# A change to a kernel

A Trainium2 kernel in raw Bass. Each change is traced through the code before it is run; then its result is given, and at the end why.

## The inputs

From the reference program:

~~~python
D_MODEL = 1024
BATCH = 1
SEQ = 512
DEPTH = 1
DEC_BATCH = 1
DEC_SEQ = 64
PAST_LEN = 512
CHUNK = 64
N_META = 16
RET_HEADS = 4
RET_DK = 64
RET_DV = 128
SWA_HEADS = 8
SWA_KV_HEADS = 2
SWA_HD = 64
WINDOW = 128
ROPE_THETA = 10000.0
N_GROUPS = 4
EXPERTS_PER_GROUP = 8
N_EXPERTS = N_GROUPS * EXPERTS_PER_GROUP
TOP_K_IN_GROUP = 2
EXPERT_FF = 256
EPS = 1e-6
NEG_INF = -1e30
RET_Q = RET_HEADS * RET_DK
RET_V = RET_HEADS * RET_DV
SWA_Q = SWA_HEADS * SWA_HD
SWA_KV = SWA_KV_HEADS * SWA_HD
MIX_WIDTH = RET_V + SWA_Q
IN_WIDTH = 2 * RET_Q + 2 * RET_V + SWA_Q + 2 * SWA_KV
SPLIT_POINTS = (RET_Q, 2 * RET_Q, 2 * RET_Q + RET_V, 2 * RET_Q + 2 * RET_V,
                2 * RET_Q + 2 * RET_V + SWA_Q, 2 * RET_Q + 2 * RET_V + SWA_Q + SWA_KV)
kernel_name = "hymba_retention_swa_hmoe_stream_step"
_drawn_inputs = setup_inputs
def setup_inputs(seed: int = 0) -> dict:
    key = jax.random.key(seed)
    ks = jax.random.split(key, 20)
    def nrm(k, shape, scale):
        return jax.random.normal(k, shape, jnp.float32) * scale
    return {
        "x_prompt": nrm(ks[0], (BATCH, SEQ, D_MODEL), 1.0),
        "x_sample": nrm(ks[1], (DEC_BATCH, DEC_SEQ, D_MODEL), 1.0),
        "cache_ret_state": nrm(ks[2], (DEPTH, DEC_BATCH, RET_HEADS, RET_DK, RET_DV), 0.1),
        "cache_swa_k": nrm(ks[3], (DEPTH, DEC_BATCH, WINDOW, SWA_KV_HEADS, SWA_HD), 1.0),
        "cache_swa_v": nrm(ks[4], (DEPTH, DEC_BATCH, WINDOW, SWA_KV_HEADS, SWA_HD), 1.0),
        "meta_tokens": nrm(ks[5], (N_META, D_MODEL), 1.0),
        "norm1_g": 1.0 + nrm(ks[6], (DEPTH, D_MODEL), 0.01),
        "w_in": nrm(ks[7], (DEPTH, D_MODEL, IN_WIDTH), D_MODEL ** -0.5),
        "q_norm_g": 1.0 + nrm(ks[8], (DEPTH, SWA_HD), 0.01),
        "k_norm_g": 1.0 + nrm(ks[9], (DEPTH, SWA_HD), 0.01),
        "ret_norm_g": 1.0 + nrm(ks[10], (DEPTH, RET_V), 0.01),
        "attn_sinks": nrm(ks[11], (DEPTH, SWA_HEADS), 0.5),
        "w_out": nrm(ks[12], (DEPTH, MIX_WIDTH, D_MODEL), MIX_WIDTH ** -0.5),
        "norm2_g": 1.0 + nrm(ks[13], (DEPTH, D_MODEL), 0.01),
        "w_group": nrm(ks[14], (DEPTH, D_MODEL, N_GROUPS), D_MODEL ** -0.5),
        "w_expert": nrm(ks[15], (DEPTH, D_MODEL, N_EXPERTS), D_MODEL ** -0.5),
        "w_gate": nrm(ks[16], (DEPTH, N_EXPERTS, D_MODEL, EXPERT_FF), D_MODEL ** -0.5),
        "w_up": nrm(ks[17], (DEPTH, N_EXPERTS, D_MODEL, EXPERT_FF), D_MODEL ** -0.5),
        "w_down": nrm(ks[18], (DEPTH, N_EXPERTS, EXPERT_FF, D_MODEL), EXPERT_FF ** -0.5),
    }
def setup_inputs(seed=0):
    import zlib
    import numpy as np
    out = dict(_drawn_inputs(seed))
    spreads = {}
    factors = {'norm1_g': 3.028,
     'q_norm_g': 8.0,
     'k_norm_g': 5.223,
     'ret_norm_g': 2.754,
     'attn_sinks': 8.0,
     'norm2_g': 3.124}
    for name, (base, spread) in spreads.items():
        noise = np.random.default_rng([zlib.crc32(name.encode()), seed]).standard_normal(out[name].shape)
        drawn = base * np.exp(spread * noise) if base else spread * noise
        out[name] = __import__('jax').numpy.asarray(drawn.astype(out[name].dtype))
    for name, factor in factors.items():
        out[name] = (out[name] * factor).astype(out[name].dtype)
    return out
~~~

## The kernel

This version passes the check below. Parts that the changes do not touch are left out, as marked.

~~~python
from contextlib import ExitStack
import numpy as np
import concourse.bass as bass
from concourse import mybir
ALU = mybir.AluOpType
ACT = mybir.ActivationFunctionType
F32 = mybir.dt.float32
F32R = mybir.dt.float32r
I32 = mybir.dt.int32
AX_X = mybir.AxisListType.X
P = 128
D = 1024
KD = D // P
SEQ, DEC, NMETA = 512, 64, 16
T_TOK = SEQ + DEC
T_ALL = T_TOK + NMETA
NT = 5
TAIL = 4
CH = 64
PAST = 512
RH, RDK, RDV = 4, 64, 128
QH, HD = 8, 64
# ... lines 23 to 26 left out
T_BOTH = T_TOK + DEC
NG, EPG = 4, 8
NE = NG * EPG
NPAIR = NE // 2
FF = 256
# ... lines 32 to 34 left out
LAST = NPAIR - 1
# ... lines 36 to 38 left out
CAP = 64
LEVELS = T_TOK // CAP
PER_LEVEL = 7
EPS = 1e-6
NEG = -1e30
# ... lines 44 to 49 left out
OUT_K = [4, 5, 6, 7, 0, 1, 2, 3]
ORDER = [TAIL, 0, 1, 2, 3]
UNITS = [(t, g, hh) for t in ORDER for hh in range(2) for g in range(2)]
RUNITS = [(t, par) for t in ORDER for par in range(2)]
# ... lines 54 to 59 stand in the diff
ENTRY = {e: i for i, e in enumerate(ENTRIES)}
def job_of(c, t):
    return NT * c + ORDER.index(t)
def halves():
# ... lines 64 to 71 left out
def plan():
    lots = halves()
    at = {x: n for n, x in enumerate(lots)}
    before = [[] for _ in range(len(lots) + 8)]
    after = [[] for _ in range(len(lots) + 8)]
# ... lines 77 to 141 left out
    for m in reversed(range(len(RUNITS))):
        after[r0 + late[m]].insert(len(after[r0 + late[m]]) if m in (1, 3, 5, 6, 7) else 0, ("rm", m))
    after[r0 + len(RUNITS) + 1].append(("states_out",))
    for n in range(2):
        for i, t in enumerate(ORDER):
            s = done(OUT0 + n, t)
# ... lines 148 to 153 stand in the diff
        if s < len(lots):
            order.append(("job",) + lots[s])
        order += after[s] + behind[s]
    free, held, steps = list(range(SIDES)), {}, []
    aside = {}
# ... lines 159 to 165 stand in the diff
        bank = held.get(key)
        if x[0:2] == ("job", SKV) and x[2] in ORDER[2:]:
            if x[2] not in aside:
                aside[x[2]] = free.pop(0)
# ... lines 170 to 181 left out
def hi_cols(t):
    lo = P * t + (DEC if t == TAIL else 0)
# ... lines 184 to 188 left out
def constants():
    p = np.arange(P)
    at, cols = {}, []
    def put(name, a):
        a = np.asarray(a, np.float32).reshape(P, -1)
        lo = sum(c.shape[1] for c in cols)
        at[name] = (lo, lo + a.shape[1])
# ... lines 196 to 200 left out
    put("slots", np.tile(p // CAP * CAP + 8 * turn + np.where(turn % 2, 7 - engine, engine) + 1, (P, 1)))
# ... lines 202 to 207 left out
    half = HD // 2
# ... lines 209 to 211 left out
    put("cos", np.concatenate([cos, cos], -1).transpose(1, 0, 2))
    put("sin", np.concatenate([-sin, sin], -1).transpose(1, 0, 2))
    gamma = 1.0 - 2.0 ** (-5.0 - np.arange(RH))
    step = np.stack([p, np.where(p < DEC, p, p - DEC)], 0)[..., None] + 1.0
    q_scale = gamma ** step
    k_scale = gamma ** -step * RDK ** -0.5
# ... lines 218 to 224 stand in the diff
    put("zeros", np.zeros((P, D)))
    return np.ascontiguousarray(np.concatenate(cols, 1)), at
def root_steps(eng, step, x, tmp, out=None):
    u, y, a = tmp[:, 0], tmp[:, 1], tmp[:, 2]
    step(eng.tensor_scalar(y.bitcast(I32), x.bitcast(I32), -0.5, float(0x5F1FFFF9), ALU.mult, ALU.add))
# ... lines 230 to 240 left out
def stream_step(nc, consts, x_prompt, x_sample, cache_ret_state, cache_swa_k, cache_swa_v,
# ... lines 242 to 245 left out
    _, at = constants()
# ... lines 247 to 255 left out
    with ExitStack() as ctx:
        def sb(name, shape, dt=F32):
            return ctx.enter_context(nc.sbuf_tensor(name, shape, dt))
# ... lines 259 to 261 left out
        def const(name, rows=P):
            return cst[0:rows, at[name][0]:at[name][1]]
        ident, iota, slots = const("ident"), const("iota"), const("slots")
# ... lines 265 to 268 left out
        with nc.sbuf_tensor("x_units", [P, 2, KD * FF], F32):
            with nc.sbuf_tensor("x_row", [P, 1, D], F32) as x_row:
                pass
        with nc.sbuf_tensor("x_sb", [P, NT, D], F32) as x_sb:
            pass
        with nc.sbuf_tensor("w_moe_x", [P, 2, KD * FF], F32) as w_moe_x:
# ... lines 275 to 287 left out
        small = sb("small", [P, 160])
        counting = sb("counting", [P, 2, P], F32R)
        soft = sb("soft", [P, DEEP, 16])
        neg_sinks = sb("neg_sinks", [P, QH // 2])
        ssq2 = sb("ssq2", [P, 2, NT])
        rstd2 = sb("rstd2", [P, NT])
        ms = sb("ms", [P, NT * QH])
# ... lines 295 to 307 left out
        def sba(name, shape, dt=F32):
# ... lines 309 to 341 left out
        with nc.sbuf_tensor("w_raw", [P, RING, 512], F32) as w_raw:
# ... lines 343 to 351 left out
        logits = sb("logits", [P, NT, NG + NE])
        r4 = sb("r4", [P, NT, NG])
        r4b = sb("r4b", [P, NT, NG])
        oh_g = sb("oh_g", [P, NT, NG])
        with nc.sbuf_tensor("w_router", [P, KD, NG + NE], F32) as w_router:
            pass
        glu_b = sb("glu_b", [P, FF])
        sb("to_slots", [P, 80])
        with nc.sbuf_tensor("units_ahead_oh", [P, OH_UNIT, KD * FF], F32):
            with nc.sbuf_tensor("oh_last", [P, 2, NT, P], F32R) as oh_last:
                pass
        w_moe_a = sb("w_moe_a", [P, UNITS_A, KD * FF])
        with nc.sbuf_tensor("units_ahead", [P, FIN_UNIT - UNITS_A, KD * FF], F32):
            with nc.sbuf_tensor("y_last", [P, 2, 2, D], F32R) as y_last:
                pass
        w_moe_b = sb("w_moe_b", [P, UNITS_B, KD * FF])
        rows = sb("rows", [P, 2, D])
        with nc.sbuf_tensor("row_oh", [P, 2 * NT, P], F32R) as row_oh:
            pass
# ... lines 371 to 376 stand in the diff
            return 2 * m + e if p == 0 else gu_unit(p, e) + m
        def xg(p):
            b = p % XROWS
            return rows[:, b, :] if b < 2 else x_row[:, 0, :] if b == 2 else y_sb[:, b - 3, :]
        over_rows = rows[:, 1, :]
        rides, rides_l = ssq_qk[:, 0:NPAIR], ssq_qk[:, NPAIR:2 * NPAIR]
        def units(i, n):
            i %= NUNIT
# ... lines 385 to 394 stand in the diff
        cand = sb("cand", [P, NT, EPG])
        oh = sb("oh", [P, 2, NT, NE])
        pair_wr = const("cos").rearrange("p (j c) -> p j c", c=2 * NPAIR)
        rank_k, row_k, row_l = small[:, 60:70], small[:, 70:80], small[:, 80:90]
        lvl_a, lvl_b, level0 = small[:, 130:140], small[:, 140:150], small[:, 150:151]
        pair_dst = sb("pair_dst", [P, 2 * NT, 2 * NPAIR], F32R)
# ... lines 401 to 414 left out
        banks = ctx.enter_context(nc.psum_tensor("banks", [P, 8, 512], F32))
        acc2, sideA = banks[:, 0:2, :], banks[:, 2:8, :]
        acc, side = banks[:, 0:NT, :], banks[:, NT:8, :]
        side3 = side[:, 2, :]
        found = acc[:, NT - 1, :]
# ... lines 420 to 427 left out
        half_used = sem("half_used")
# ... lines 429 to 438 left out
        x2_add = sem("x2_add")
# ... lines 440 to 445 left out
        dve_step = sem("dve_step")
# ... lines 447 to 481 left out
        sq2 = sem("sq2")
        rstd2_rdy = sem("rstd2_rdy")
        ms2_rdy = sem("ms2_rdy")
        hn_out = sem("hn_out")
        rows_clear = sem("rows_clear")
        hT_ps = sem("hT_ps")
        hT_ev = sem("hT_ev")
        lg_ps = sem("lg_ps")
        lg_ev = sem("lg_ev")
        r_exp = sem("r_exp")
        r_expd = sem("r_expd")
        m_ready = sem("m_ready")
        rank_ps = sem("rank_ps")
        oh_ready = sem("oh_ready")
        idx_ps = sem("idx_ps")
# ... lines 497 to 557 left out
        nth = {}
# ... lines 559 to 586 left out
        def _(sp):
# ... lines 588 to 639 left out
            sp.wait_ge(half_used, OUT1)
# ... lines 641 to 643 left out
            sp.wait_ge(acc_done, NJ)
# ... lines 645 to 649 left out
            sp.wait_ge(sq2, 2 * NT)
# ... lines 651 to 697 left out
            for t in range(NT):
# ... lines 699 to 701 left out
                else:
                    sp.dma_start(ys, y_tok(t, 0)[0:DEC, :]).then_inc(fin_out, 16)
            sp.wait_ge(fin_out, 16 * NT)
        @block.gpsimd
        def _(pool):
            def alone():
                pool.sem_inc(pool_pass, 1)
# ... lines 709 to 715 left out
            def step(ins):
                ins.then_inc(root_step, 1)
                steps[0] += 1
                pool.wait_ge(root_step, steps[0])
            def low(e, b):
# ... lines 721 to 724 left out
                pool.wait_ge(hi_done, nth["hi", e])
                nc.gpsimd.tensor_tensor(w_lo[:, s, :], w_raw[:, s, :], w_hi[:, s, :].bitcast(F32), ALU.subtract
                                        ).then_inc(split, 1)
            def factors(c, t, b):
# ... lines 729 to 732 left out
                pool.wait_ge(raw_sq_used, nth["sums", c, t])
                step(nc.gpsimd.tensor_scalar(ms[:, 0:n], ssq_qk[:, cols], 1.0 / HD, EPS, ALU.mult, ALU.add))
                root_steps(nc.gpsimd, step, ms[:, 0:n], root[:, :, 0:n], rstd_qk[:, cols])
                pool.sem_inc(qk_root, 1)
            def ret_root(m, b):
# ... lines 738 to 743 left out
                pool.sem_inc(root_ready, 1)
            does = {"lo": low, "root": factors, "ro": ret_root, "small_in": small_in}
            for kind, *args in STEPS:
# ... lines 747 to 753 stand in the diff
            y2 = root_steps(nc.gpsimd, step, ms[:, 0:NT], root[:, :, 0:NT])
            nc.gpsimd.tensor_copy(rstd2[:, :], y2).then_inc(rstd2_rdy, 1)
            def gather(p):
# ... lines 757 to 786 left out
            with pool.If(n_most > CAP):
# ... lines 788 to 790 left out
                with pool.Fori(1, LEVELS) as lv:
                    pool.wait_ge(L_idx, lv)
                    alone()
                    with pool.Fori(0, NPAIR) as p:
# ... lines 795 to 809 left out
                                                bounds_check=2 * T_TOK - 1, oob_is_err=False).then_inc(L_out, 16)
                        pool.wait_ge(L_out, it * 16 + 16)
                        pool.sem_inc(L_done, 1)
# ... lines 813 to 819 stand in the diff
            busy = {b: [] for b in range(SIDES)}
            def take(b):
                for s, n in busy[b]:
                    pe.wait_ge(s, n)
            def xT(t, half, b):
# ... lines 825 to 830 left out
                xv = x_sb[0:R, t, :].rearrange("p (q k) -> p k q", k=KD)
                take(b)
                for j in range(4):
# ... lines 834 to 839 stand in the diff
                out = c >= OUT0
                R = out_rows(t) if out else rows_of(t)
                width = CHUNKS[c][1] if not out else 512
# ... lines 843 to 855 left out
                if c == OUT0:
                    if half == 0:
                        pe.wait_ge(o_hi, 4 * i + 4)
                        pe.wait_ge(o_lo, 4 * i + 4)
                    else:
# ... lines 861 to 866 stand in the diff
                    cols = slice(256 * (kk % 2), 256 * (kk % 2) + 256) if c == SKV else slice(0, 512)
                    wh, wl = w_hi[:, e % RING, cols], w_lo[:, e % RING, cols]
                    if not out:
                        a_hi, a_lo = xT_hi[half][:, kk % 4, :], xT_lo[half][:, kk % 4, :]
# ... lines 871 to 886 left out
                elif i == NT - 1 and SKV < c:
                    l.then_inc(half_used, 1)
            def kT(t, b):
                R = rows_of(t)
                take(b)
                pe.wait_ge(posted, nth["post", SKV, TAIL if t == TAIL else 0])
# ... lines 893 to 898 left out
            def qT(t, b):
                R = out_rows(t)
                take(b)
                pe.wait_ge(posted, nth["post", SQ, t])
# ... lines 903 to 910 left out
            def rT_(t, b):
                R = rows_of(t)
                take(b)
                pe.wait_ge(posted, nth["post", RQK, t])
# ... lines 915 to 920 left out
            def score(i, b):
# ... lines 922 to 926 left out
                pe.wait_ge(qT_ev, nth["qT", t])
# ... lines 928 to 953 left out
            def value(i, b):
# ... lines 955 to 961 left out
                for c2 in range(2 if t < TAIL else 1):
                    if t == TAIL:
                        lots = [(cache_v[:, gc], 0, P), (sv[0:n, t, gc], 1, n)]
                    else:
                        before = v_shift[:, t, gc] if c2 else (sv[:, t - 1, gc] if t else None)
# ... lines 967 to 981 left out
            def meta_state(par, b):
                take(b)
                pe.wait_ge(acc_free, job_of(RV, TAIL) + 1)
                pe.wait_ge(posted, nth["post", RQK, TAIL])
# ... lines 986 to 990 left out
            def ret_scores(m, b):
# ... lines 992 to 998 left out
                pe.wait_ge(rT_ev, nth["rT", t])
# ... lines 1000 to 1051 left out
            def ret_T(m, b):
# ... lines 1053 to 1061 left out
            def hid_T(n, t, b):
# ... lines 1063 to 1065 left out
                for j in range(4):
                    lo = 512 * n + P * j
# ... lines 1068 to 1070 left out
            def logit(n, t, b):
# ... lines 1072 to 1080 left out
                busy[b] = [(lg_ev, nth["logit", n, t])]
            does = {"xT": xT, "job": job, "kT": kT, "qT": qT, "rT": rT_, "score": score, "pT": probs_T,
                    "value": value, "meta_state": meta_state, "ra": ret_scores, "ro": ret_out, "rm": ret_T,
                    "hT": hid_T, "logit": logit}
# ... lines 1085 to 1108 stand in the diff
                gv = of.rearrange("p (q k) -> p k q", k=KD)
                for k in range(KD):
                    l = nc.tensor.transpose(into[:, k // 4, (k % 4) * P:(k % 4) * P + P], gv[:, k, :], ident)
                return l
# ... lines 1113 to 1174 left out
            find_rows(32, pair_wr, row_oh.bitcast(F32)).then_inc(wr_ps, 1)
# ... lines 1176 to 1267 left out
        def _(act):
            af = nc.scalar.activation
            steps = [0]
            def step(ins):
                ins.then_inc(act_step, 1)
                steps[0] += 1
                act.wait_ge(act_step, steps[0])
# ... lines 1275 to 1290 left out
            def row_square(t, b):
# ... lines 1292 to 1298 left out
                af(rqk[0:R, 0:2, :].rearrange("p a n -> p (a n)"), x_sb[0:R, t, :], ACT.Square,
                   accum_out=ssq[0:R, t:t + 1]).then_inc(sq_done, 1)
# ... lines 1301 to 1338 left out
            def gate_of(t, b):
# ... lines 1340 to 1342 left out
                if both_parts(RG, t):
                    act.wait_ge(raw_sq_used, 2 * NT)
                    af(tail_lo[0:DEC, :], acc2[DEC:2 * DEC, j % 2, :], ACT.Copy, scale=r1_up).then_inc(fold_lo, 1)
                    return
                af(gate[0:R, t, :], acc2[0:R, j % 2, :], ACT.Sigmoid, scale=rstd1[0:R, t:t + 1]).then_inc(gate_z, 1)
            def gate_sum(t, b):
                act.wait_ge(fold_sum, 1)
                af(tail_lo[0:DEC, :], gate[0:DEC, t, :], ACT.Sigmoid).then_inc(gate_z, 1)
# ... lines 1351 to 1369 left out
            def kT(t, b):
                R = rows_of(t)
                act.wait_ge(k_ps, nth["kT", t])
                if t == TAIL:
                    nc.scalar.copy(skT[:, CACHE0:CACHE0 + P], sideA[:, b, P:2 * P])
                nc.scalar.copy(skT[:, P * t:P * t + R], sideA[:, b, 0:R]).then_inc(kT_ev, 1)
            def rT_(t, b):
                R = rows_of(t)
                act.wait_ge(r_ps, nth["rT", t])
# ... lines 1379 to 1381 left out
                nc.scalar.copy(rT[:, i % 2, :, 0:R],
                               sideA[:, b, :].rearrange("p (j n) -> p j n", j=4)[:, :, 0:R]).then_inc(rT_ev, 1)
            def row_factors(t, b):
                act.wait_ge(qk_root, nth["root", SQ, t])
# ... lines 1386 to 1412 left out
            def value(i, b):
# ... lines 1414 to 1416 left out
                nc.scalar.copy(mix_hi[:, 2 * g + hh, P * t:P * t + R], sideA[:, b, 0:R]).then_inc(o_hi, 1)
            def ret_out(m, b):
# ... lines 1419 to 1424 left out
                af(squares[0:R, m % DEEP, :], sideA[0:R, b, 2 * P:], ACT.Square).then_inc(ro_sq, 1)
            def ret_T(m, b):
# ... lines 1427 to 1436 left out
            def square(n, t, b):
                R = out_rows(t)
                act.wait_ge(*evicted(job_of(OUT0 + n, t)))
                act.wait_ge(ssq_clear, 2)
                if nth["square", n, t] > 1:
                    act.wait_ge(sq2, nth["square", n, t] - 1)
# ... lines 1443 to 1449 stand in the diff
                    "states_out": states_out, "square": square}
            for kind, *args in STEPS:
                if kind in does:
# ... lines 1453 to 1455 left out
            af(small[:, 20:25], small[:, 25:30], ACT.Exp).then_inc(r_expd, 1)
            af(small[:, 155:156], ident[:, 0:1], ACT.Sigmoid)
            def pair_exp(p):
                of = wr[:, 0, p:p + 1] if p < LAST else small[:, 157:158]
# ... lines 1460 to 1462 left out
                af(glu_a[:, :], acc[:, p % 2, 0:FF], ACT.Sigmoid, scale=of).then_inc(e_exp, 1)
# ... lines 1464 to 1475 left out
            with act.If(n_most > CAP):
                act.wait_ge(y_out[0], YOUT[0])
                act.wait_ge(y_out[1], YOUT[1])
                act.sem_inc(L_ye, 1)
                act.sem_inc(L_done, 1)
# ... lines 1481 to 1490 left out
        def _(dve):
            tt = nc.vector.tensor_tensor
            ts = nc.vector.tensor_scalar
            stt = nc.vector.scalar_tensor_tensor
            red = nc.vector.tensor_reduce
            steps = [0]
            def step(ins):
                ins.then_inc(dve_step, 1)
                steps[0] += 1
                dve.wait_ge(dve_step, steps[0])
            step(nc.vector.memset(ssq[:, :], 1.0))
            dve.sem_inc(ssq_clear, 1)
            step(nc.vector.memset(ssq_qk[:, :], 1.0))
            step(nc.vector.memset(ssq2[:, :, :], 1.0))
            dve.sem_inc(ssq_clear, 1)
            def lows_done(n):
                return n if n < 8 else n + 2
            def xT_low(n):
# ... lines 1509 to 1511 left out
                tt(xT_lo[half][:, :, P * t:P * t + R], part[:, half, :, 0:R],
                   xT_hi[half][:, :, hi_cols(t)].bitcast(F32), ALU.subtract).then_inc(xt_lo, 1)
# ... lines 1514 to 1527 left out
            def rows_factor(b):
# ... lines 1529 to 1531 left out
                dve.sem_inc(rstd_ready, 1)
                nc.vector.tensor_copy(r1_up, rstd1[0:DEC, TAIL:TAIL + 1]).then_inc(rstd_ready, 1)
            def tables(a, b):
# ... lines 1535 to 1545 left out
                table, by = (rope_gk, 1.0) if a else (rope_gq, HD ** -0.5)
# ... lines 1547 to 1552 left out
            def counts(b):
                lo = at["before"][0]
# ... lines 1555 to 1679 left out
            def value(i, b):
# ... lines 1681 to 1683 left out
                tok = slice(P * t, P * t + R)
                lo = mix_lo[:, 2 * g + hh, tok] if t < TAIL else mix_hi[:, 2 * g + hh, T_TOK:T_BOTH]
                tt(lo, sideA[:, b, 0:R], mix_hi[:, 2 * g + hh, tok].bitcast(F32), ALU.subtract).then_inc(o_lo, 1)
# ... lines 1687 to 1694 left out
            def ret_scores(m, b):
# ... lines 1696 to 1699 left out
                tt(ret_aT[0:R, m % DEEP, :, 0:R], sideA[0:R, b, 0:2 * P].rearrange("p (j n) -> p j n", j=2)[:, :, 0:R],
                   causal[0:R, 0:R].unsqueeze(1).to_broadcast([R, 2, R]), ALU.mult).then_inc(ra_ev, 1)
            def ret_out(m, b):
# ... lines 1703 to 1709 left out
                tmp = h_b[hs, 0:2 * RDV].rearrange("p (i v) -> p i v", i=2)
# ... lines 1711 to 1716 left out
                ts(ms_r[0:R, q, :], ssq[0:R, 0:2], 1.0 / RDV, EPS, ALU.mult, ALU.add).then_inc(ms_ready, 1)
            def gate_of(t, b):
                R = rows_of(t)
                j = job_of(RG, t)
                if both_parts(RG, t):
                    dve.wait_ge(fold_lo, 2)
                    stt(out=gate[0:DEC, t, :], in0=acc2[0:DEC, j % 2, :], scalar=rstd1[0:DEC, t:t + 1],
                        in1=tail_lo[0:DEC, :], op0=ALU.mult, op1=ALU.add).then_inc(fold_sum, 1)
                    return
                dve.wait_ge(gate_z, ORDER.index(t) + 1)
                stt(out=gate[0:R, t, :], in0=acc2[0:R, j % 2, :], scalar=rstd1[0:R, t:t + 1], in1=gate[0:R, t, :],
                    op0=ALU.mult, op1=ALU.mult).then_inc(gate_ev, 1)
            def gate_sum(t, b):
                dve.wait_ge(gate_z, 1)
                tt(gate[0:DEC, t, :], gate[0:DEC, t, :], tail_lo[0:DEC, :], ALU.mult).then_inc(gate_ev, 1)
            def ret_norm(m, b):
# ... lines 1733 to 1735 left out
                dve.wait_ge(gate_ev, ORDER.index(t) + 1)
# ... lines 1737 to 1746 left out
            def ret_T(m, b):
# ... lines 1748 to 1753 left out
                tt(part_r[:, q, :, 0:R], sideA[:, b, 0:2 * P].rearrange("p (j n) -> p j n", j=2)[:, :, 0:R],
                   retgT[:, par:4:2].unsqueeze(2).to_broadcast([P, 2, R]), ALU.mult).then_inc(rm_part, 1)
                dve.wait_ge(rm_hi, m + 1)
                dst = (slice(None), slice(par, 4, 2), slice(P * t, P * t + R))
                lo = xT_lo_a[dst] if t < TAIL else xT_hi_a[:, par:4:2, T_TOK:T_BOTH]
                tt(lo, part_r[:, q, :, 0:R], xT_hi_a[dst].bitcast(F32), ALU.subtract).then_inc(rm_lo, 1)
            def evict(c, t, b):
# ... lines 1761 to 1776 left out
                l.then_inc(x2_add, 1)
            def hid_T(n, t, b):
# ... lines 1779 to 1783 left out
                tt(hnT[:, q % DEEP, :, 0:R], sideA[:, b, :].rearrange("p (j n) -> p j n", j=4)[:, :, 0:R],
                   g2_both[:, 1, 4 * n:4 * n + 4].unsqueeze(2).to_broadcast([P, 4, R]), ALU.mult
                   ).then_inc(hT_ev, 1)
            def logit(n, t, b):
                R = out_rows(t)
# ... lines 1789 to 1845 stand in the diff
            step(tt(o2_sum, o2[:, :, :, 0], o2[:, :, :, 1], ALU.add))
# ... lines 1847 to 1867 stand in the diff
                return ts(idx[:, :], found[:, 0:2 * NPAIR], FAR, None, ALU.add)
            def to_wr():
                return nc.vector.tensor_copy(wr[:, :, :].rearrange("p c a -> p (c a)"), found[:, 32:32 + 2 * NPAIR])
            dve.wait_ge(idx_ps, 1)
# ... lines 1872 to 1875 left out
            def rows_in(p, at=side):
# ... lines 1877 to 1880 left out
                tt(xgT[:, u], at[:, 0:2, :].rearrange("p b (j n) -> p (b j) n", j=4),
                   g2T.unsqueeze(2).to_broadcast([P, KD, P]), ALU.mult).then_inc(xg_ev, 1)
# ... lines 1883 to 1885 left out
            dve.sem_inc(r_exp, 1)
# ... lines 1887 to 1897 left out
            dve.sem_inc(wr_ready, 1)
# ... lines 1899 to 1901 left out
            dve.sem_inc(slots_ready, 1)
# ... lines 1903 to 1916 left out
            def act_in(p):
# ... lines 1918 to 1920 left out
                of = wr[:, :, p] if p < LAST else small[:, 157:159]
                glu_steps(p % 2, p, [of[:, c:c + 1] for c in range(2)]).then_inc(e_act, 1)
# ... lines 1923 to 1931 left out
            dve.sem_inc(wr_ev, 1)
            dve.wait_ge(xg_half, 1)
            for half in range(2):
# ... lines 1935 to 1937 left out
                tt(xgT[:, 0, ks], side[:, half, :].rearrange("p (j n) -> p j n", j=4),
                   g2T[:, ks].unsqueeze(2).to_broadcast([P, 4, P]), ALU.mult).then_inc(xg_ev if half else xg_half_ev, 1)
# ... lines 1940 to 1961 left out
            def lows(q):
                of = xg(LAST - 1 + q)
# ... lines 1964 to 1979 left out
            with dve.If(n_most > CAP):
                for u in range(2):
                    dve.wait_ge(y_out[u], YOUT[u])
                with dve.Fori(1, LEVELS) as lv:
# ... lines 1984 to 1992 left out
                    dve.sem_inc(L_oh, 1)
# ... lines 1994 to 1998 left out
                    with dve.Fori(0, NPAIR) as p:
                        it = (lv - 1) * NPAIR + p
                        dve.wait_ge(L_xt, it + 2)
                        tt(xgT[:, 0], side[:, 0:2, :].rearrange("p b (j n) -> p (b j) n", j=4),
                           g2T.unsqueeze(2).to_broadcast([P, KD, P]), ALU.mult).then_inc(L_xe, 1)
# ... lines 2004 to 2022 left out
            lows(1)
            sums_in(0)
            sums_in(1)
# ... lines 2026 to 2032 stand in the diff
        "w_in", "q_norm_g", "k_norm_g", "ret_norm_g", "attn_sinks", "w_out", "norm2_g", "w_group",
        "w_gate", "w_up", "w_down"]
_OUTS = [(1, SEQ, D), (1, DEC, D), (1, 1, RH, RDK, RDV), (1, 1, WINDOW, 2, HD), (1, 1, WINDOW, 2, HD),
         (1, 1, RH, RDK, RDV), (1, 1, WINDOW, 2, HD), (1, 1, WINDOW, 2, HD)]
def kernel(**inputs):
# ... lines 2038 to 2042 left out
    table, _ = constants()
    arrays, args = {"in_consts_dram": table}, []
    args.append(nc.dram_tensor("in_consts_dram", table.shape, _mybir.dt.float32, kind="ExternalInput").ap())
    for name in _INS:
# ... lines 2047 to 2055 left out
        args.append(nc.dram_tensor(f"in_{name}_dram", a.shape, _mybir.dt.from_np(a.dtype), kind="ExternalInput").ap())
    for i, shape in enumerate(_OUTS):
        args.append(nc.dram_tensor(f"out_{i}_dram", shape, _mybir.dt.float32, kind="ExternalOutput").ap())
# ... lines 2059 to 2061 left out
~~~

## The check

Each version is built for the chip and then run in the instruction-level simulator with its race detector on. The run must end, and the outputs must be finite and agree with the reference within bounds. A version can fail by a data race, a semaphore race, a deadlock, NaN or inf, wrong values, a read of memory that it has not written, or a refusal by the build. The simulator fills memory that was never written with NaN and refuses most reads of bytes that still belong to an earlier tile.

## Change 1, to the kernel above

~~~diff
--- before.py
+++ after.py
@@ -54,6 +54,8 @@
 OUT0 = len(CHUNKS)
 OUT1 = OUT0 + 1
 NJ = NT * (OUT0 + 2)
+AHEAD = 3
+RANK_BANK = 5
 SIDES = 6
 DEEP = 3
 ENTRIES = [(SKV, q) for q in range(4)] + [(c, k) for c in range(1, OUT0 + 2) for k in range(KD)]
@@ -148,6 +150,11 @@
             after[s].append(("square", n, t))
             after[s + 1].append(("hT", n, t))
             after[s + 2].append(("logit", n, t))
+    last = at[OUT1, ORDER[-1], 0]
+    after[last - 1].append(("choose",))
+    before[last + 1].append(("rank_in",))
+    after[last + 1].append(("rows_picked",))
+    after[last + 2].append(("rows_placed",))
     order = []
     for s in range(len(before)):
         order += before[s]
@@ -159,7 +166,11 @@
     last = {"xT": "xT", "kT": "kT", "qT": "qT", "rT": "rT", "meta_state": "meta_state", "score": "value", "ra": "rm",
             "hT": "logit"}
     unit = {"score": "u", "norm": "u", "pT": "u", "value": "u", "ra": "r", "ro": "r", "rn": "r", "rm": "r"}
+    ranked = False
     for x in order:
+        if x[0] == "choose":
+            ranked = True
+            free.remove(RANK_BANK)
         kind, key = x[0], (unit.get(x[0], "h" if x[0] in ("hT", "logit") else x[0]),) + x[1:]
         if kind in last:
             held[key] = free.pop(0)
@@ -218,7 +229,7 @@
     put("ret_scale", np.concatenate([q_scale, k_scale], -1).transpose(1, 0, 2))
     head = 2 * np.arange(2)[None, :] + (p[:, None] >= 64)
     put("decay", np.stack([gamma[head] ** n for n in (P, DEC, NMETA)], 1))
-    tok = np.arange(NT)[None, :] * P + p[:, None]
+    tok = np.asarray(ORDER)[None, :] * P + p[:, None]
     dest = np.stack([np.stack([tok, tok + T_TOK * k], -1) for k in range(2)], 1) - FAR
     put("dest", dest)
     put("pair_row1", np.tile(np.arange(NE) % 2 * CAP + 1, (P, 1)))
@@ -371,6 +382,8 @@
         y_sb = sb("y_sb", [P, 2, D])
         actv = sb("actv", [P, FF])
         actT = sb("actT", [P, 2, P])
+        scratch = y_sb[:, 1, 2 * NT * P - D:]
+        ahead_sum = sb("ahead_sum", [P, NE], F32R)
         def gu_unit(p, e):
             return max(6 * p - 2, 0) + 2 * e
         def gu_at(p, e, m):
@@ -385,10 +398,6 @@
             return w_moe_a[:, i:i + n, :] if i < UNITS_A else w_moe_b[:, i - UNITS_A:i - UNITS_A + n, :]
         def dn_at(p, e):
             return w_moe_x[:, e, :] if p == 0 else units(6 * p + 2 + e, 1)[:, 0, :]
-        r32 = glu_b[:, 0:NT * NE].rearrange("p (t g e) -> p t g e", t=NT, g=NG)
-        rank1 = actv[:, 0:NT * NE].rearrange("p (t e) -> p t e", t=NT)
-        oh_e = actT[:, :, :].rearrange("p a n -> p (a n)")[:, 0:2 * NT * EPG].rearrange(
-            "p (k t e) -> p k t e", k=2, t=NT)
         chosen = sb("chosen", [P, NT + 1, NE], F32R)
         el = sb("el", [P, NT, EPG])
         el2 = sb("el2", [P, NT, EPG])
@@ -747,7 +756,7 @@
                 if kind in does:
                     does[kind](*args)
             pool.wait_ge(acc_done, NJ)
-            for n, of in enumerate((y_sb[:, 1, 2 * NT * P - D:], x_row[DEC:, 0, :], rows[:, :, :])):
+            for n, of in enumerate((x_row[DEC:, 0, :], rows[:, :, :])):
                 nc.gpsimd.memset(of, 0.0).then_inc(rows_clear, 1)
                 pool.wait_ge(rows_clear, n + 1)
             pool.wait_ge(ms2_rdy, 1)
@@ -813,7 +822,7 @@
             for t in (2, 3):
                 pool.wait_ge(yg_in[t], yg_all[t])
                 nc.gpsimd.tensor_tensor(y_tok(t, 0), y_tok(t, 0), y_tok(t, 1), ALU.add).then_inc(rows_clear, 1)
-                pool.wait_ge(rows_clear, 2 + t)
+                pool.wait_ge(rows_clear, 1 + t)
         @block.tensor
         def _(pe):
             mm = nc.tensor.matmul
@@ -834,6 +843,15 @@
                     l = nc.tensor.transpose(sideA[:, b, j * P:j * P + R], xv[:, 4 * half + j, :], ident[0:R, 0:R])
                 l.then_inc(xt_ps, 1)
                 busy[b] = [(xt_part, n)]
+            def ranks_ahead():
+                pe.wait_ge(m_ready, 1)
+                take(RANK_BANK)
+                mm(side3[:, 0:NE * AHEAD], counting[:, 0, :], chosen[:, 0:AHEAD, :].rearrange("p t e -> p (t e)"),
+                   start=True, stop=False)
+                for s in range(1, AHEAD):
+                    l = mm(side3[:, NE * s:NE * AHEAD], counting[:, 1, :],
+                           chosen[:, 0:AHEAD - s, :].rearrange("p t e -> p (t e)"), start=False, stop=(s == AHEAD - 1))
+                l.then_inc(rank_ps, 1)
             def job(c, t, half, b):
                 i = ORDER.index(t)
                 j = NT * c + i
@@ -861,6 +879,8 @@
                         pe.wait_ge(rm_hi, 2 * i + 2)
                         pe.wait_ge(rm_lo, 2 * i + 2)
                 for kk in range(4 * half, 4 * half + 4):
+                    if j == NJ - 1 and kk == KD - 1:
+                        ranks_ahead()
                     e = ENTRY[c, kk // 2 if c == SKV else kk]
                     if i == 0:
                         pe.wait_ge(split, nth["lo", e])
@@ -1085,24 +1105,33 @@
             for kind, *args in STEPS:
                 if kind in does:
                     does[kind](*args)
-            pe.wait_ge(m_ready, 1)
+            def find_row(c, table, oh_rows, j, start, stop):
+                return mm(found[:, c:c + 2 * NPAIR], oh_rows[:, j, :], table[:, j, :], start=start, stop=stop)
+            def find_rows(c, table, oh_rows):
+                for j in range(2 * NT):
+                    l = find_row(c, table, oh_rows, j, j == 0, j == 2 * NT - 1)
+                return l
+            pe.wait_ge(m_ready, 2)
             for b in range(SIDES):
                 take(b)
-            mm(side3[:, 0:NE * (NT + 1)], counting[:, 0, :], chosen[:, :, :].rearrange("p t e -> p (t e)"),
+            mm(side3[:, NE * AHEAD:NE * (NT + 1)], counting[:, 0, :], chosen[:, AHEAD:, :].rearrange("p t e -> p (t e)"),
                start=True, stop=False)
-            for s in range(1, NT + 1):
-                l = mm(side3[:, NE * s:NE * (NT + 1)], counting[:, 1, :],
-                       chosen[:, 0:NT + 1 - s, :].rearrange("p t e -> p (t e)"), start=False, stop=(s == NT))
+            mm(side3[:, NE * AHEAD:NE * (NT + 1)].rearrange("p (t e) -> p t e", e=NE), counting[:, 1, :],
+               ahead_sum[:, :].unsqueeze(1).to_broadcast([P, NT + 1 - AHEAD, NE]), start=False, stop=False)
+            for s in range(1, NT + 1 - AHEAD):
+                l = mm(side3[:, NE * (AHEAD + s):NE * (NT + 1)], counting[:, 1, :],
+                       chosen[:, AHEAD:NT + 1 - s, :].rearrange("p t e -> p (t e)"), start=False, stop=(s == NT - AHEAD))
             l.then_inc(rank_ps, 1)
-            def find_rows(c, table, oh_rows, half=None):
-                for j in range(2 * NT):
-                    if half is not None and j % NT == 0:
-                        pe.wait_ge(half, j // NT + 1)
-                    l = mm(found[:, c:c + 2 * NPAIR], oh_rows[:, j, :], table[:, j, :], start=(j == 0),
-                           stop=(j == 2 * NT - 1))
-                return l
+            pe.wait_ge(oh_ready, 2)
+            for k in range(2):
+                for i in range(AHEAD):
+                    find_row(0, pair_dst, row_oh, NT * k + i, k == 0 and i == 0, False)
+            pe.wait_ge(oh_ready, 3)
+            for k in range(2):
+                for i in range(AHEAD, NT):
+                    l = find_row(0, pair_dst, row_oh, NT * k + i, False, k == 1 and i == NT - 1)
+            l.then_inc(idx_ps, 1)
             pe.wait_ge(x2_add, 2 * NT)
-            find_rows(0, pair_dst, row_oh, oh_ready).then_inc(idx_ps, 1)
             for _ in range(9):
                 mm(acc[:, 1, :], counting[:, 0, :], row_oh[:, 0:4, :].rearrange("p j n -> p (j n)"), start=True, stop=True)
             def rows_T(of, into=side):
@@ -1443,7 +1472,7 @@
                 if n:
                     act.dma_start(hn_d[P * t:P * t + R, :], x_sb[0:R, t, :]).then_inc(hn_out, 16)
                 af(xsq[0:R, :], x_sb[0:R, t, 512 * n:512 * n + 512], ACT.Square,
-                   accum_out=ssq2[0:R, n, t:t + 1]).then_inc(sq2, 1)
+                   accum_out=ssq2[0:R, n, ORDER.index(t):ORDER.index(t) + 1]).then_inc(sq2, 1)
             does = {"hi": high, "rq": row_factors, "xT": xT, "xsq": row_square, "cache_in": cache_in, "evict": evict, "sums": squares_of, "gate": gate_of, "gate2": gate_sum, "meta_v": meta_v,
                     "kv_out": keys_out, "kT": kT, "rT": rT_,
                     "score": score, "pT": probs_T, "value": value, "ro": ret_out, "rm": ret_T,
@@ -1789,57 +1818,103 @@
                 if n == 0 and t == ORDER[0]:
                     step(nc.vector.memset(logits[:, :, :], 0.0))
                 dve.wait_ge(lg_ps, nth["logit", n, t])
-                ps = sideA[0:R, b, 0:NG + NE]
+                i, ps = ORDER.index(t), sideA[0:R, b, 0:NG + NE]
                 if n == 0:
-                    nc.vector.tensor_copy(logits[0:R, t, :], ps).then_inc(lg_ev, 1)
+                    nc.vector.tensor_copy(logits[0:R, i, :], ps).then_inc(lg_ev, 1)
                 else:
-                    tt(logits[0:R, t, :], logits[0:R, t, :], ps, ALU.add).then_inc(lg_ev, 1)
+                    tt(logits[0:R, i, :], logits[0:R, i, :], ps, ALU.add).then_inc(lg_ev, 1)
+            def choose_of(lo, n, r32, cand, el, el2, oh_e):
+                of = slice(lo, lo + n)
+                gl, groups = logits[:, of, 0:NG], oh_g[:, of, :]
+                def col(c):
+                    return small[:, c + lo:c + lo + n]
+                def wide(ap, w):
+                    return ap.unsqueeze(2).to_broadcast([P, n, w])
+                def iota_n(w):
+                    return small[:, 100:100 + w].unsqueeze(1).to_broadcast([P, n, w])
+                def lowest(out, c, w):
+                    step(red(col(120), c, AX_X, ALU.min))
+                    step(tt(out, c, wide(col(120), w), ALU.is_equal))
+                step(red(col(30), gl, AX_X, ALU.max))
+                step(tt(r4[:, of, :], gl, wide(col(30), NG), ALU.subtract))
+                step(stt(out=cand[:, :, 0:NG], in0=r4[:, of, :], scalar=0.0, in1=iota_n(NG), op0=ALU.is_equal, op1=ALU.mult))
+                lowest(groups, cand[:, :, 0:NG], NG)
+                e4 = logits[:, of, NG:].rearrange("p t (g e) -> p t g e", g=NG)
+                step(tt(r32, e4, groups.unsqueeze(3).to_broadcast([P, n, NG, EPG]), ALU.mult))
+                step(red(el, r32.rearrange("p t g e -> p t e g"), AX_X, ALU.add))
+                step(red(col(35), el, AX_X, ALU.max))
+                step(tt(el, el, wide(col(35), EPG), ALU.subtract))
+                step(stt(out=cand, in0=el, scalar=0.0, in1=iota_n(EPG), op0=ALU.is_equal, op1=ALU.mult))
+                lowest(oh_e[:, 0], cand, EPG)
+                step(stt(out=el2, in0=oh_e[:, 0], scalar=NEG, in1=el, op0=ALU.mult, op1=ALU.add))
+                step(red(col(40), el2, AX_X, ALU.max))
+                step(tt(cand, el2, wide(col(40), EPG), ALU.is_equal))
+                step(tt(cand, cand, iota_n(EPG), ALU.mult))
+                lowest(oh_e[:, 1], cand, EPG)
+                if lo == 0:
+                    dve.wait_ge(half_used, OUT1)
+                    step(nc.vector.memset(chosen[:, AHEAD:, :].bitcast(F32), 0.0))
+                for k in range(2):
+                    step(tt(oh[:, k, of].rearrange("p t (g e) -> p t g e", g=NG),
+                            oh_e[:, k].unsqueeze(2).to_broadcast([P, n, NG, EPG]),
+                            groups.unsqueeze(3).to_broadcast([P, n, NG, EPG]), ALU.mult))
+                if lo == 0:
+                    step(nc.vector.memset(oh[DEC:, :, 0, :], 0.0))
+                step(tt(chosen[:, of, :], oh[:, 0, of], oh[:, 1, of], ALU.add))
+                if lo == 0:
+                    two, by_tile = scratch[:, 504:504 + NE], [chosen[:, i, :].bitcast(F32) for i in range(AHEAD)]
+                    step(tt(two, by_tile[0], by_tile[1], ALU.add))
+                    step(tt(ahead_sum[:, :], two, by_tile[2], ALU.add))
+                dve.sem_inc(m_ready, 1)
+            def rank_of(lo, n, rank1):
+                ranks = side3[:, NE * lo:NE * (lo + n)].rearrange("p (t e) -> p t e", t=n)
+                step(tt(rank1, ranks, const("pair_row1").unsqueeze(1).to_broadcast([P, n, NE]), ALU.add))
+                step(stt(out=rank1, in0=ranks, scalar=float(CAP), in1=rank1, op0=ALU.is_lt, op1=ALU.mult))
+            def rows_by_kind(lo, n):
+                return row_l[:, :].rearrange("p (k t) -> p k t", k=2)[:, :, lo:lo + n]
+            def pick_of(lo, n, rank1, tmp):
+                step(tt(tmp, oh[:, :, lo:lo + n, :], rank1.unsqueeze(1).to_broadcast([P, 2, n, NE]), ALU.mult))
+                step(red(rows_by_kind(lo, n), tmp, AX_X, ALU.add))
+            def place_of(lo, n):
+                return tt(row_oh[:, :, :].rearrange("p (k t) s -> p k t s", k=2)[:, :, lo:lo + n, :],
+                          slots.unsqueeze(1).unsqueeze(1).to_broadcast([P, 2, n, P]),
+                          rows_by_kind(lo, n).unsqueeze(3).to_broadcast([P, 2, n, P]), ALU.is_equal)
+            def lot(lo, *shape):
+                n = int(np.prod(shape))
+                of = scratch[:, lo:lo + n]
+                if len(shape) == 2:
+                    return of.rearrange("p (a b) -> p a b", a=shape[0])
+                return of.rearrange("p (a b c) -> p a b c", a=shape[0], b=shape[1])
+            ahead_rank, ahead_tmp = lot(216, AHEAD, NE), lot(312, 2, AHEAD, NE)
+            def choose(b):
+                dve.wait_ge(lg_ev, nth["logit", 1, ORDER[AHEAD - 1]])
+                choose_of(0, AHEAD, lot(0, AHEAD, NG, EPG), lot(96, AHEAD, EPG), lot(120, AHEAD, EPG), lot(144, AHEAD, EPG),
+                          lot(168, 2, AHEAD, EPG))
+            def rank_in(b):
+                dve.wait_ge(rank_ps, 1)
+                rank_of(0, AHEAD, ahead_rank)
+            def rows_picked(b):
+                pick_of(0, AHEAD, ahead_rank, ahead_tmp)
+            def rows_placed(b):
+                place_of(0, AHEAD).then_inc(oh_ready, 1)
             does = {"xT": xT, "xT_end": xT_end, "tail_low": tail_low, "rstd1": rows_factor, "tables": tables, "counts": counts, "root": key_factors, "evict": evict, "sums": sums, "post": post,
                     "gate": gate_of, "gate2": gate_sum, "meta_own": meta_own, "qT": qT, "score": score, "norm": norm,
                     "value": value, "meta_state": meta_state, "ra": ret_scores, "ro": ret_out,
-                    "rn": ret_norm, "rm": ret_T, "hT": hid_T, "logit": logit}
+                    "rn": ret_norm, "rm": ret_T, "hT": hid_T, "logit": logit, "choose": choose, "rank_in": rank_in,
+                    "rows_picked": rows_picked, "rows_placed": rows_placed}
             for kind, *args in STEPS:
                 if kind in does:
                     does[kind](*args)
+            dve.wait_ge(lg_ev, 2 * NT)
             dve.wait_ge(sq2, 2 * NT)
-            step(tt(ms[:, 0:NT], ssq2[:, 0, :], ssq2[:, 1, :], ALU.add))
-            step(ts(ms[:, 0:NT], ms[:, 0:NT], 1.0 / D, EPS, ALU.mult, ALU.add))
-            dve.sem_inc(ms2_rdy, 1)
-            dve.wait_ge(lg_ev, 2 * NT)
-            gl = logits[:, :, 0:NG]
-            col = lambda lo: small[:, lo:lo + NT]
-            def wide(ap, n):
-                return ap.unsqueeze(2).to_broadcast([P, NT, n])
-            def iota_n(n):
-                return small[:, 100:100 + n].unsqueeze(1).to_broadcast([P, NT, n])
-            def lowest(oh_out, n):
-                c = cand[:, :, 0:n]
-                step(red(col(120), c, AX_X, ALU.min))
-                step(tt(oh_out, c, wide(col(120), n), ALU.is_equal))
-            step(red(col(30), gl, AX_X, ALU.max))
-            step(tt(r4[:, :, :], gl, wide(col(30), NG), ALU.subtract))
-            step(stt(out=cand[:, :, 0:NG], in0=r4[:, :, :], scalar=0.0, in1=iota_n(NG), op0=ALU.is_equal, op1=ALU.mult))
-            lowest(oh_g[:, :, :], NG)
-            e4 = logits[:, :, NG:].rearrange("p t (g e) -> p t g e", g=NG)
-            step(tt(r32[:, :, :, :], e4, oh_g[:, :, :].unsqueeze(3).to_broadcast([P, NT, NG, EPG]), ALU.mult))
-            step(red(el[:, :, :], r32[:, :, :, :].rearrange("p t g e -> p t e g"), AX_X, ALU.add))
-            step(red(col(35), el[:, :, :], AX_X, ALU.max))
-            step(tt(el[:, :, :], el[:, :, :], wide(col(35), EPG), ALU.subtract))
-            step(stt(out=cand[:, :, :], in0=el[:, :, :], scalar=0.0, in1=iota_n(EPG), op0=ALU.is_equal, op1=ALU.mult))
-            lowest(oh_e[:, 0], EPG)
-            step(stt(out=el2[:, :, :], in0=oh_e[:, 0], scalar=NEG, in1=el[:, :, :], op0=ALU.mult, op1=ALU.add))
-            step(red(col(40), el2[:, :, :], AX_X, ALU.max))
-            step(tt(cand[:, :, :], el2[:, :, :], wide(col(40), EPG), ALU.is_equal))
-            step(tt(cand[:, :, :], cand[:, :, :], iota_n(EPG), ALU.mult))
-            lowest(oh_e[:, 1], EPG)
-            for k in range(2):
-                step(tt(oh[:, k].rearrange("p t (g e) -> p t g e", g=NG),
-                        oh_e[:, k].unsqueeze(2).to_broadcast([P, NT, NG, EPG]),
-                        oh_g[:, :, :].unsqueeze(3).to_broadcast([P, NT, NG, EPG]), ALU.mult))
-            step(nc.vector.memset(oh[DEC:, :, TAIL, :], 0.0))
-            step(nc.vector.memset(chosen[:, NT, :].bitcast(F32), 0.0))
-            step(tt(chosen[:, 0:NT, :], oh[:, 0], oh[:, 1], ALU.add))
-            dve.sem_inc(m_ready, 1)
+            n = NT - AHEAD
+            choose_of(AHEAD, n, glu_b[:, 0:n * NE].rearrange("p (t g e) -> p t g e", t=n, g=NG), cand[:, 0:n, :],
+                      el[:, 0:n, :], el2[:, 0:n, :],
+                      actT[:, :, :].rearrange("p a n -> p (a n)")[:, 0:2 * n * EPG].rearrange("p (k t e) -> p k t e", k=2, t=n))
+            def col(lo):
+                return small[:, lo:lo + NT]
+            def wide(ap, w):
+                return ap.unsqueeze(2).to_broadcast([P, NT, w])
             o2 = oh[:, :, :, :].rearrange("p k t (a b) -> p (k t) a b", b=2)
             o2_sum = pair_sum.rearrange("p (j a) -> p j a", a=NPAIR)
             by_kind = [P, 2 * NT, 2, NPAIR]
@@ -1847,21 +1922,21 @@
             step(tt(pair_dst[:, :, :].rearrange("p j (c a) -> p j c a", c=2),
                     o2_sum.unsqueeze(2).to_broadcast(by_kind),
                     const("dest").rearrange("p (j c) -> p j c", c=2).unsqueeze(3).to_broadcast(by_kind), ALU.mult))
+            dve.sem_inc(oh_ready, 1)
             def pick(dst, values, tmp):
                 step(tt(tmp, oh[:, :, :, :], values.unsqueeze(1).to_broadcast([P, 2, NT, NE]), ALU.mult))
                 step(red(dst, tmp.rearrange("p k t e -> p (k t) e"), AX_X, ALU.add))
             ps_rank = side3[:, 0:NE * NT].rearrange("p (t e) -> p t e", t=NT)
             row1 = const("pair_row1").unsqueeze(1).to_broadcast([P, NT, NE])
             pick_tmp = xsq[:, 0:2 * NT * NE].rearrange("p (k t e) -> p k t e", k=2, t=NT)
-            dve.wait_ge(rank_ps, 1)
-            step(tt(rank1[:, :, :], ps_rank, row1, ALU.add))
-            step(stt(out=rank1.rearrange("p t e -> p (t e)"), in0=side3[:, 0:NE * NT], scalar=float(CAP),
-                     in1=rank1.rearrange("p t e -> p (t e)"), op0=ALU.is_lt, op1=ALU.mult))
-            pick(row_l[:, :], rank1[:, :, :], pick_tmp)
-            for h in range(2):
-                tt(row_oh[:, NT * h:NT * h + NT, :], slots.unsqueeze(1).to_broadcast([P, NT, P]),
-                   row_l[:, NT * h:NT * h + NT].unsqueeze(2).to_broadcast([P, NT, P]), ALU.is_equal
-                   ).then_inc(oh_ready, 1)
+            dve.wait_ge(rank_ps, 2)
+            last_rank = actv[:, 0:n * NE].rearrange("p (t e) -> p t e", t=n)
+            rank_of(AHEAD, n, last_rank)
+            pick_of(AHEAD, n, last_rank, pick_tmp[:, :, 0:n, :])
+            place_of(AHEAD, n).then_inc(oh_ready, 1)
+            step(tt(ms[:, 0:NT], ssq2[:, 0, :], ssq2[:, 1, :], ALU.add))
+            step(ts(ms[:, 0:NT], ms[:, 0:NT], 1.0 / D, EPS, ALU.mult, ALU.add))
+            dve.sem_inc(ms2_rdy, 1)
             step(red(most[:, :], side3[:, NE * NT:NE * NT + NE], AX_X, ALU.max))
             step(nc.vector.tensor_copy(most_i[:, :], most[:, :]))
             def rows_to_idx():
@@ -2026,7 +2101,7 @@
             for i in (2, 3):
                 if i == 3:
                     row_in(4)
-                dve.wait_ge(rows_clear, 2 + i)
+                dve.wait_ge(rows_clear, 1 + i)
                 sums_in(i)
             sums_in(4)
 _INS = ["x_prompt", "x_sample", "cache_ret_state", "cache_swa_k", "cache_swa_v", "meta_tokens", "norm1_g",
~~~

### Trace

1. Hunks in order.
 - Constants: AHEAD=3, RANK_BANK=5.
 - Plan: steps choose, rank_in, rows_picked, rows_placed; bank 5 leaves `free`; `dest` follows ORDER.
 - Buffers: `scratch` = y_sb[:,1,256:], 768 columns; `ahead_sum` [P,32] F32R; old r32, rank1, oh_e names go.
 - Pool: the y_sb memset goes; rows_clear targets fall by one.
 - PE: `ranks_ahead` inside the last job; rank and find matmuls split; m_ready 2, rank_ps 2, oh_ready 3.
 - ACT: ssq2 column by ORDER index.
 - DVE: logits by ORDER index; choosing split 3 + 2; the ms step moves later.

2. Plan positions. With L lots and both halves of a tile adjacent, `at[OUT1, 3, 0]` is L-2. Tile ORDER[2]=1 then ends at L-5 and its logit sits in after[L-3]. choose goes to after[last-1] = after[L-3], appended later, so the logit precedes it. `halves()` and `done` are left out; these numbers rest on adjacent halves.

3. Does `free.remove(5)` raise an error? At choose, the "h" bank of (1, tile 1) ends with its logit, and hT of tile 2 comes in after[L-2]. Attention and retention units should be finished. The release lines are left out, but nothing printed holds bank 5 there. `ranked` is never read in printed lines, which is harmless: a removed, unheld bank is not handed out again.

4. Deadlock? DVE choose waits `half_used` ≥ OUT1. The increment is guarded by `i == NT - 1 and SKV < c`, one for each c in 1..OUT1, so OUT1 in all; its last comes from the last tile's first half, lot L-2. On PE that lot follows logit 1 and needs only evictions placed before choose. PE then reaches lot L-1, and at kk=7 waits m_ready 1, which choose gives. DVE rank_in stands in before[L-1] and waits rank_ps 1, given inside lot L-1 at kk=7. Before kk=7, PE issues hT of tile 2, which waits for that tile's eviction; DVE has it in after[L-3], ahead of rank_in. `take(RANK_BANK)` waits on consumers older than choose. No cycle appears.

5. Is the rank bank right? sideA is banks 2..7, so index 5 is bank 7; side3 = side[:,2] = bank NT+2 = 7. The open job group is in acc2, banks 0 and 1. As the Trainium skill's PSUM page states, a start clears written bits across one 2 KiB bank only, so the job's partial sum survives the insertion.

6. First ranks. counting[:,0] over chosen[0:3] fills columns 0:96 with start. s=1 adds chosen[0:2] to 32:96; s=2 adds chosen[0:1] to 64:96 with stop. Each of three tiles gets all earlier tiles.

7. Second ranks. Start on 96:192 clears bits of the bank, not the data in 0:96, and that part needs no more accumulation. ahead_sum, broadcast three times, is added to tiles 3, 4, 5. s=1 adds chosen[3:5] to 128:192; s=2 adds chosen[3:4] to 160:192. Tile 5 totals ahead_sum + chosen 3 + chosen 4; its own chosen row is zero from `memset(chosen[:, AHEAD:, :]...)`, since the second call overwrites only 3:5. `most` is correct.

8. Could PE write bank 7 while rank_in reads it? PE waits m_ready 2, which DVE increments after rank_in's two `step` waits. Ordered. The later reads wait rank_ps 2.

9. Scratch layout: r32 0:96, cand to 120, el to 144, el2 to 168, oh_e 48 columns to 216, rank 216:312, tmp 192 columns to 504, two 504:536. No overlap, inside 768. row_oh occupies 1280 columns from the start of y_sb, as it was freed just before y_sb was allocated; it ends at y_sb[:,1,256], where scratch begins.

10. The removed memset. Columns 536:768 of scratch are not written by the new code, and `xg` may hand y_sb[:,1] to a gather that skips rows. Could NaN remain there? y_sb lies between `logits` and `chosen`, in space that the earlier w_raw block used; the new half_used wait before `chosen` suggests that this block reaches as far as `chosen`. Old finite weights would then lie there, as x_row[0:DEC] already keeps stale x. The lines naming that block's tensors are left out, so this is the main residual risk, not a shown fault.

11. Do scratch writes race with the weight ring? They come before the half_used wait, while `chosen` and `oh` come after. The slots under scratch cannot be computed, because RING is left out. rows_placed writes row_oh in after[L], behind the DVE eviction of the last job, which needs that job finished, so ring bytes there are idle.

12. rows_clear: two memsets give 2; Pool t=2 raises it to 3 and waits 3, t=3 waits 4. DVE waits 3 and 4. The counts agree. The gathers into y_sb depend on indices that DVE makes after its last scratch read.

13. oh_ready: rows_placed 1, pair_dst 2, the last place 3, all from DVE in queue order. PE at 2 uses row_oh tiles 0..2 for both kinds and all of pair_dst; at 3 it uses the rest. One start, one stop in `found`, bank 4, after take of every bank.

14. Index consistency. logits, ssq2, oh, `dest` and row_l all now use ORDER position; position 0 is the tail, and `memset(oh[DEC:, :, 0, :], 0.0)` follows it, starting at partition 64. rstd2 is made from ssq2 in the same order. Changing rank order only permutes slots, with indices and weights moving alike.

15. Operands: row_oh writes have three free dims; rank reads take one PSUM tensor plus SBUF; F32R outputs are written by DVE. xsq as pick_tmp follows the sq2 wait. The PE wait on x2_add still precedes the filler into bank 1.

16. Forecast: no certain fault is found. The riskiest access is ranks_ahead within the last job; the half_used wait and the order of rank_in after tile 2's eviction close its cycle. The unzeroed part of y_sb and unseen aliasing keep some doubt. The version should pass.

Verdict before the run: it passes the check (chance of passing: 73 in 100).

### Result

The version passed the check. It also gave the right result on a Trainium2 chip.

## Why change 1 passed

A near version failed with a data race:

~~~text
RaceCondition: Single-core race (core 0)
READ(logits) without proper synchronization with prior op WRITE(logits) which is DVE instruction #431, but this READ is only synchronized with DVE instructions through #430.
Prior Instruction I-5488 : DVE TensorTensor wait:S[lg_ps]>=8 out=[dt.float32@logits_set+72:[[180, 128], [1, 36]]] in=[dt.float32@logits_set+72:[[180, 128], [1, 36]], dt.float32@banks_set+3072:[[4096, 128], [1, 36]]] op=AluOpType.add  update:S[lg_ev]++1
Current Instruction I-5490 : DVE TensorReduce wait:S[x2_add]>=9 out=[dt.float32@small_set+30:[[160, 128], [1, 3]]] in=[dt.float32@logits_set:[[180, 128], [36, 3], [1, 4]]] op=AluOpType.max axis=AxisListType.X  update:S[dve_step]++1
~~~

From that version to this one (the hunks that bear on the fault; 6 others are left out):

~~~diff
--- before.py
+++ after.py
@@ -1886,5 +1888,5 @@
             ahead_rank, ahead_tmp = lot(216, AHEAD, NE), lot(312, 2, AHEAD, NE)
             def choose(b):
-                dve.wait_ge(x2_add, NT + AHEAD + 1)
+                dve.wait_ge(lg_ev, nth["logit", 1, ORDER[AHEAD - 1]])
                 choose_of(0, AHEAD, lot(0, AHEAD, NG, EPG), lot(96, AHEAD, EPG), lot(120, AHEAD, EPG), lot(144, AHEAD, EPG),
                           lot(168, 2, AHEAD, EPG))
@@ -1904,4 +1906,6 @@
                 if kind in does:
                     does[kind](*args)
+            dve.wait_ge(lg_ev, 2 * NT)
+            dve.wait_ge(sq2, 2 * NT)
             n = NT - AHEAD
             choose_of(AHEAD, n, glu_b[:, 0:n * NE].rearrange("p (t g e) -> p t g e", t=n, g=NG), cand[:, 0:n, :],
~~~

The easiest break is the new read of `logits` in the middle of the logit steps. `choose_of(0, AHEAD, ...)` starts with `red(col(30), gl, ...)` over ORDER positions 0 to 2. The last write there is the `tt(logits[0:R, i, :], ...)` of position 2, on the same engine. That write increments only `lg_ev`; it is not wrapped in `step`, so no `dve_step` wait covers it.

`dve.wait_ge(lg_ev, nth["logit", 1, ORDER[AHEAD - 1]])` closes it. The message's `S[lg_ps]>=8` gives that count as 8: five logits of n = 0 and three of n = 1.

The near version waited `x2_add` at NT + AHEAD + 1 = 9 instead. The message names the pair exactly: I-5488 writes 36 columns at `logits_set+72`, position 2, and I-5490 reads the first 4 columns of each of positions 0 to 2, synchronised only through DVE #430, not #431. The ninth eviction is issued just before this logit add, so its count does not cover the add.

The deciding rule comes from the message, and the Trainium skill's VectorE page agrees: the drain does not make a same-engine read-after-write safe. The second call needs the same, and `dve.wait_ge(lg_ev, 2 * NT)` now precedes it. The near version lacks that wait as well; the run stopped at the first pair. The near version on a chip: not run.

The trace in hindsight. The pass was foreseen, but the line that mattered was never tested: step 2 has "so the logit precedes it", which is queue order only, and no step cites either `lg_ev` wait. Steps 4 to 8 decided the forecast, with sound deadlock and rank counts.

Step 11 is false in "They come before the half_used wait": scratch columns 0:216 do, but 216:536 (ranks, tmp, `two`) are written after it. Step 13 is false in "all of pair_dst": at `oh_ready` 2 PE reads 6 of its 10 rows, and the other 4 at 3.

Steps 2, 3, 10 and 11 rested on left-out lines. The build settles the removal of bank 5; the simulator run showed no failure from the dropped memset or the ring aliasing, and the chip run gave the right result.

To carry over. When a VectorE read is moved up beside the VectorE writes that feed it, check that a wait or an explicit drain covers the last of them, for instance a wait on the semaphore those very writes increment, at the count of the last one; queue order or the count of an earlier step does not cover it.
